# A change to a kernel

A Trainium2 kernel in raw Bass. Each change is traced through the code before it is run; then its result is given, and at the end why.

## The inputs

From the reference program:

~~~python
D_MODEL = 2048
BATCH = 1
SEQ = 256
DEPTH = 2
DEC_BATCH = 8
DEC_SEQ = 1
PAST_LEN = 2048
PAGE_SIZE = 128
N_A_LAYERS = DEPTH // 2
N_B_LAYERS = DEPTH - N_A_LAYERS
RMS_EPS = 1e-6
D_POOL = D_MODEL
POOL_WINDOWS = (2, 4, 8, 16)
N_POOL_GROUPS = len(POOL_WINDOWS)
POOL_GROUP_DIM = D_POOL // N_POOL_GROUPS
POOL_STATE = max(POOL_WINDOWS) - 1
HEAD_DIM = 128
DIL_PATTERNS = ((128, 1), (512, 4), (2048, 16))
N_DIL_GROUPS = len(DIL_PATTERNS)
HEADS_PER_GROUP = D_MODEL // 256
N_KV_HEADS = HEADS_PER_GROUP // 2
KV_DIM = N_KV_HEADS * HEAD_DIM
DIL_BLOCK = 128
MAX_WINDOW = max(w for w, _ in DIL_PATTERNS)
N_MEM = 256
MEM_HEADS = 4
MEM_HEAD_DIM = 128
MEM_DIM = MEM_HEADS * MEM_HEAD_DIM
D_FF = -(-8 * D_MODEL // (3 * 256)) * 256
kernel_name = 'yoco_pool_dilated_mem_decoder_step'
~~~

The reference program's inputs, by name, type and shape:

~~~text
x_prompt: float32 [1, 256, 2048]
x_sample: float32 [8, 1, 2048]
mem_prompt: float32 [1, 256, 2048]
state_pool: float32 [1, 8, 15, 2048]
cache_win_k: float32 [8, 2048, 4, 128]
cache_win_v: float32 [8, 2048, 4, 128]
cache_mem_k: float32 [2, 8, 256, 4, 128]
cache_mem_v: float32 [2, 8, 256, 4, 128]
norm_mix: float32 [2, 2048]
norm_mem_q: float32 [2, 2048]
norm_mem_kv: float32 [2, 2048]
norm_ffn: float32 [2, 2048]
pool_w_in: float32 [1, 2048, 2048]
pool_w_group: float32 [1, 4, 512, 512]
pool_scale: float32 [1, 2048]
pool_w_out: float32 [1, 2048, 2048]
norm_kv: float32 [2048]
w_k_shared: float32 [2048, 512]
w_v_shared: float32 [2048, 512]
dil_w_q: float32 [1, 2048, 3072]
dil_w_o: float32 [1, 1024, 2048]
mem_w_q: float32 [2, 2048, 512]
mem_w_k: float32 [2, 2048, 512]
mem_w_v: float32 [2, 2048, 512]
mem_w_o: float32 [2, 512, 2048]
ffn_w_gate: float32 [2, 2048, 5632]
ffn_w_up: float32 [2, 2048, 5632]
ffn_w_down: float32 [2, 5632, 2048]
norm_final: float32 [2048]
~~~

## The kernel

This version passes the check below. Parts that the changes do not touch are left out, as marked.

~~~python
from contextlib import ExitStack
import numpy as np
import concourse.bass as bass
from concourse import mybir
F32 = mybir.dt.float32
F32R = mybir.dt.float32r
ALU = mybir.AluOpType
ACT = mybir.ActivationFunctionType
AX = mybir.AxisListType
P = 128
D = 2048
DC = D // P
TP = 256
TS = 8
T = TP + TS
FF = 5632
FC = FF // P
MEMD = 512
NH_MEM = 4
KVH = 4
NG = 3
NH = 8
DILS = (1, 4, 16)
PAST = 2048
WIN_KEYS = 128
NST = 15
# ... lines 27 to 29 left out
BLK = 2048
NSPLIT = 4
PARTS = (16, 16, 12)
GAIN = {"memkv": (0, 16), "mix": (32, 48), "memq": (64, 80), "ffn": (96, 112), "kv": (128,), "final": (144,),
        "scale": (160,)}
PHASES = [
    ("memload0", 0, 2), ("memload1", 0, 1), ("xload", 0, 1), ("memload2", 0, 1),
    ("memv0", 4, 1), ("memk0", 4, 2), ("memv1", 4, 1), ("memk1", 4, 2),
    ("win", 16, 8), ("grp", 4, 8), ("wout", 16, 8),
# ... lines 39 to 45 stand in the diff
]
N0, G0 = {}, {}
_n = _g = 0
for _name, _nb, _ni in PHASES:
    N0[_name], G0[_name] = _n, _g
# ... lines 51 to 53 left out
TURN0, _t = {}, 0
for _name, _nb, _ni in PHASES:
    if _nb == 0:
        TURN0[_name] = _t
        _t += _ni
CACHED = [(("mem", 0), 7), (("mem", 1), 8), (("x", 0), 11), (("x", 1), 12), (("x", 2), 13), (("state", 0), 14)]
# ... lines 60 to 78 stand in the diff
XHI = {"memkv0": 0, "mix0": 1}
XS0 = {"memq0": 0, "ffn0": 16, "kv": 32, "mix1": 48, "memq1": 64, "ffn1": 80}
SIDE = {"xs": 0, "xt": 1, "st": 5, "vt": 7}
SQ0 = {"memq0": 0, "ffn0": 1, "kv": 2, "memq1": 3, "ffn1": 4, "final": 5}
STAT = {"mem": 1, "mix0": 2, "memq0": 3, "ffn0": 4, "kv": 5, "memq1": 6, "ffn1": 7, "final": 8}
def trunk(nc, a, o):
    (y_p, y_s, pool_p, pool_s, wk_p, wv_p, k_s, v_s, mem_k_p, mem_v_p) = o
    ctx = ExitStack()
    with ctx:
        def sb(name, shape, dt=F32):
            return ctx.enter_context(nc.sbuf_tensor(name, shape, dt))
        def sem(name):
            return ctx.enter_context(nc.semaphore(name))
        with nc.sbuf_tensor("whi", [P, NSPLIT, BLK], F32R) as whi:
            pass
        whi_flat = sb("whi_flat", [P, NSPLIT, BLK])
        with nc.sbuf_tensor("wlo", [P, NSPLIT, BLK], F32R) as wlo:
            pass
        raw = sb("raw", [P, NSPLIT, BLK])
        kx = sb("kx", [P, 2 * BLK])
        x = sb("x", [P, DC, T])
        with nc.sbuf_tensor("xs", [P, DC, 2, T], F32R) as xs:
            pass
        xs_flat = sb("xs_flat", [P, DC * 2 * T])
        with nc.sbuf_tensor("hA", [P, 8, 2, T], F32R) as hA:
            pass
        hA_flat = sb("hA_flat", [P, 8 * 2 * T])
        with nc.sbuf_tensor("hB", [P, 8, 2, T], F32R) as hB:
            pass
        att = sb("att", [P, 16 * T])
        mKT = sb("mKT", [P, 2, NH_MEM, TP])
        mV = sb("mV", [P, 2, 2, MEMD])
        kv_flat = sb("kv_flat", [P, KVH * T + 2 * MEMD])
        KT = kv_flat[:, 0:KVH * T].rearrange("p (h t) -> p h t", h=KVH)
        V = kv_flat[:, KVH * T:KVH * T + 2 * MEMD].rearrange("p (c k) -> p c k", c=2)
        mask = sb("mask", [P, NG, 2 * P])
        ident = sb("ident", [P, P])
# ... lines 116 to 121 left out
        small = sb("small", [P, 32])
        ssqc = sb("ssqc", [P, 6])
        memT = kx[:, :].rearrange("p (m t) -> p m t", m=DC)
# ... lines 125 to 146 stand in the diff
        upF = tmp[:, 4 * T:6 * T].rearrange("p (m t) -> p m t", m=2)
        UP = TP + 16
# ... lines 149 to 158 left out
        zF = xs_flat[:, 0:16 * T].rearrange("p (j m t) -> p j m t", j=8, m=2)
        gain_rows = att[:, 2048:2304]
# ... lines 161 to 182 stand in the diff
        ident_in, gains_in, mask_in = sem("ident_in"), sem("gains_in"), sem("mask_in")
        raw_in = [[sem(f"raw_in{i}_{half}") for half in range(2)] for i in range(NSPLIT)]
        hi_ready, lo_ready = sem("hi_ready"), sem("lo_ready")
        half_used = sem("half_used")
        turned = sem("turned")
        acc_free = sem("acc_free")
# ... lines 189 to 191 left out
        h_ready = sem("h_ready")
# ... lines 193 to 198 left out
        s_ready, s_free = sem("s_ready"), sem("s_free")
        nb_ready, e_ready, p_ready = sem("nb_ready"), sem("e_ready"), sem("p_ready")
        t_ready, pt_ready = sem("t_ready"), sem("pt_ready")
        o_ready, os_ready = sem("o_ready"), sem("os_ready")
        scored = sem("scored")
# ... lines 204 to 210 stand in the diff
        y_stored = sem("y_stored")
        stored = [sem("stored0"), sem("stored1")]
        out_done = sem("out_done")
        side_turned, side_free = sem("side_turned"), sem("side_free")
        vs_done = sem("vs_done")
        rows_staged = sem("rows_staged")
        vrep_in = sem("vrep_in")
        def counter():
            seen = {}
            def following(eng, which):
                seen[which.name] = seen.get(which.name, 0) + 1
                eng.wait_ge(which, seen[which.name])
# ... lines 223 to 227 left out
        def quad_block(w, i, k0=0):
# ... lines 229 to 265 left out
        def cached(key, j=0):
# ... lines 267 to 275 left out
            if key[0] == "state":
                return (mKT[:, 1, :, :], mV[:, 1, :, :])[j].rearrange("p c k -> p (c k)")
# ... lines 278 to 286 stand in the diff
            if kind == "mem":
                eng.dma_start(cached(key), a["mem_prompt"][0, i * P:(i + 1) * P, :]).then_inc(done, 16)
            elif key == ("x", 0):
                eng.dma_start(cached(key), a["x_prompt"][0, 0:P, :]).then_inc(done, 16)
# ... lines 291 to 294 left out
            elif kind == "state":
                rows = a["state_pool"][0].rearrange("b t c -> (b t) c")
                for j in range(2):
                    eng.dma_start(cached(key, j)[0:TS * NST, :], rows[:, 1024 * j:1024 * (j + 1)]).then_inc(done, 16)
            elif kind[0] == "m":
# ... lines 300 to 310 stand in the diff
            eng.wait_ge(raw_in[n % NSPLIT][half], more * 4 + 16 * (n // NSPLIT + 1))
        def half_block(buf, n, half):
# ... lines 313 to 317 left out
        def output_item(k):
            c, j = divmod(k, 2)
            rows, dst = (P, raw[:, c, :]) if c < 2 else (TS, att[0:TS, 0:D])
            g = G0["y"] + k
            banks = ab if c == 1 else acc
            at = 2 * j if c == 1 else 2 * (g % 2)
            src = banks[0:rows, at:at + 2, :].rearrange("p b c -> p (b c)")
            return rows, dst[:, 1024 * j:1024 * (j + 1)], src, Rc[0:rows, c:c + 1]
        block = ctx.enter_context(nc.Block())
# ... lines 327 to 334 stand in the diff
                        for i in (1, 3):
                            load_cached(eng, (f"mv{l}", i))
# ... lines 337 to 393 left out
        def _(eng):
# ... lines 395 to 402 left out
            def upto(n):
                while at[0] <= min(n, NBLOCKS - 1):
                    hi(at[0])
                    at[0] += 1
# ... lines 407 to 416 left out
            def softmax_exp(parts):
                following(eng, nb_ready)
                for out, in_, b, d in parts:
                    last = nc.scalar.activation(out, in_, ACT.Exp, bias=small[:, b:b + 1], scale=SCALE,
                                                accum_out=small[:, d:d + 1])
                last.then_inc(e_ready, 1)
# ... lines 423 to 426 left out
            def copy_item(g, out, in_):
                eng.wait_ge(acc_free, g)
                nc.scalar.copy(out, in_).then_inc(acc_free, 1)
# ... lines 430 to 592 left out
                    high_tiles("kv", 4 * q + 2 * j, G0["f0d2"] + 2 * q + j)
# ... lines 594 to 597 left out
            for m in range(0, DC, 2):
                if m % 8 == 0:
                    eng.wait_ge(half_used, 2 * (N0["vsh"] + 3 + m // 8))
# ... lines 601 to 606 stand in the diff
            for hp in range(4):
                for j in range(6):
                    upto(N0["dq"] + 6 * hp + j + 2)
                    if hp == 0 and j == 1:
                        side_copy(SIDE["vt"], V.rearrange("p c k -> p (c k)"))
# ... lines 612 to 642 stand in the diff
            memory_queries(1)
            mem_attention(1)
# ... lines 645 to 652 left out
            for k in range(1, 6, 2):
# ... lines 654 to 656 left out
                rows, dst, src, r = output_item(k)
                nc.scalar.activation(dst, src, ACT.Copy, scale=r).then_inc(y_out[1], 1)
        @block.tensor
        def _(eng):
            mm = nc.tensor.matmul
            following = counter()
            def block_ready(n, half, more=0):
                eng.wait_ge(lo_ready, more * 2 + (2 * n + half + 1))
            def item_free(g, more=0):
                if g >= 2:
                    eng.wait_ge(acc_free, more + (g - 1))
            def products(out, s, col, tile, first, last):
                hi_, lo_ = tile
                w_hi, w_lo = whi[:, s, col:col + P], wlo[:, s, col:col + P]
                mm(out, w_hi, hi_, start=first, stop=False)
                mm(out, w_hi, lo_, start=False, stop=False)
                return mm(out, w_lo, hi_, start=False, stop=last)
            def xtile(k, width=T):
                return xs[:, k, 0, 0:width], xs[:, k, 1, 0:width]
            def htile(k, width=T):
                h, k = (hA, k) if k < 8 else (hB, k - 8)
                return h[:, k, 0, 0:width], h[:, k, 1, 0:width]
            def xs_wait(gen):
                return lambda k: eng.wait_ge(xs_ready, 16 * GEN[gen] + k + 1)
# ... lines 681 to 699 left out
            def pair_phase(name, items, nb, tile, ready=None, width=T, after_first=None):
                for j in range(items):
                    pair_item(N0[name] + nb * j, G0[name] + j, nb, tile, ready if j == 0 else None, width=width,
                              after_first=after_first if j == 0 else None)
# ... lines 704 to 754 left out
            def turn_item(g, parts):
                item_free(g)
                for rows, j, n, src in parts:
                    last = nc.tensor.transpose(acc[0:rows, 2 * (g % 2) + j // 4, (j % 4) * P:(j % 4) * P + n],
                                               src, ident[0:src.shape[0], 0:src.shape[0]])
                last.then_inc(turned, 1)
# ... lines 761 to 876 left out
            hd = H0["dil"]
            def dil_scores(h):
                a_, hh, kv = (h // 2) % 2, h % 2, h // 2
                eng.wait_ge(acc_free, G0["dq"] + 3 * (h // 2) + 3)
                if h == 0:
# ... lines 882 to 971 stand in the diff
            eng.wait_ge(ident_in, 16)
# ... lines 973 to 1034 left out
            def turn_shared(k, of, g):
                eng.wait_ge(acc_free, g + 2)
                side_turn(SIDE[k], [(P, 4 * c + h, P, of[:, h, c * P:(c + 1) * P]) for c in range(2) for h in range(KVH)])
            def turn_shared_samples(k, of):
                side_turn(SIDE[k] + 1, [(TS, h, P, of[:, h, TP:T]) for h in range(KVH)])
# ... lines 1040 to 1058 stand in the diff
                g = G0["y"] + k
                if k == 1:
# ... lines 1061 to 1071 left out
                rows, t0 = (P, c * P) if c < 2 else (TS, TP)
# ... lines 1073 to 1078 left out
        def _(eng):
# ... lines 1080 to 1087 left out
            def upto(n):
                while at[0] <= min(n, NBLOCKS - 1):
                    lo(at[0])
                    at[0] += 1
# ... lines 1092 to 1305 left out
            def maxima(parts):
                for in_, c, ax in parts:
                    v.tensor_reduce(small[:, c + 8:c + 9], in_, ax, ALU.max)
                eng.drain()
                for i, (_, c, _) in enumerate(parts):
                    last = v.tensor_scalar(small[:, c:c + 1], small[:, c + 8:c + 9], -SCALE, None, ALU.mult)
                    if i == len(parts) - 1:
                        last.then_inc(nb_ready, 1)
            def inverses(c, n=2):
                following(eng, e_ready)
                v.reciprocal(small[:, c + 12:c + 12 + n], small[:, c + 4:c + 4 + n])
                eng.drain()
            def head_out(h, src):
                v.tensor_copy(hA[:, h, 0, 0:TP], src)
                eng.drain()
                v.tensor_tensor(hA[:, h, 1, 0:TP], src, hA[:, h, 0, 0:TP].bitcast(F32), ALU.subtract).then_inc(h_ready, 1)
            def samples_out(bank, heads, q):
                src = bank.rearrange("p (m r) -> p r m", r=32)[:, 0:heads, :]
                dst = [hA[:, 0:heads, part, TP + 4 * q:TP + 4 * q + 4] for part in range(2)]
                v.tensor_copy(dst[0], src)
                eng.drain()
                return v.tensor_tensor(dst[1], src, dst[0].bitcast(F32), ALU.subtract)
# ... lines 1328 to 1420 left out
            def ffn(l, gen):
                for part in range(3):
                    n, g, turns = N0[f"f{l}g{part}"], G0[f"f{l}g{part}"], PARTS[part] // 2
                    e0 = 22 * l + sum(PARTS[:part]) // 2
                    def turn(i, h, t):
                        first = part == 0 and isinstance(i, int)
# ... lines 1427 to 1436 left out
                        eng.drain()
                        block_used(n + 3, 4 * i)
                        v.tensor_tensor(upF, banks(g + 1), siluF, ALU.mult).then_inc(acc_free, 1)
# ... lines 1440 to 1445 stand in the diff
                        turn(0, hA, slice(0, 2))
                        first = 1
# ... lines 1448 to 1451 left out
                    if part < 2:
                        nd, gd = N0[f"f{l}d{part}"], G0[f"f{l}d{part}"]
                        with eng.Fori(0, 4) as i:
                            for j in range(2):
# ... lines 1456 to 1458 left out
                                dst = x[:, bass.ds(4 * i + 2 * j, 2), :]
# ... lines 1460 to 1490 left out
            for j in range(2):
# ... lines 1492 to 1495 left out
                        low_tiles("mix1", m)
# ... lines 1497 to 1499 left out
                v.tensor_tensor(VT[:, 2 * j:2 * j + 2, :], banks(G0["vsh"] + j), twice(R[:, :]), ALU.mult).then_inc(acc_free, 1)
            upto(N0["dq"] + 1)
            for m in range(DC // 2, DC, 2):
                low_tiles("mix1", m)
# ... lines 1504 to 1509 stand in the diff
                upper, lower = scores_of(h)
                S1 = upper.rearrange("p (g j) -> p g j", g=NG)
                S0 = lower.rearrange("p (g j) -> p g j", g=NG)
                v.tensor_tensor(S1, ab[:, 0:2, :].rearrange("p b (g j) -> p (b g) j", j=TP)[:, 0:NG, :], mask[:, :, :], ALU.add)
                v.tensor_tensor(S0, ab[:, 2, 0:384].rearrange("p (g j) -> p g j", g=NG), mask[:, :, P:2 * P], ALU.add).then_inc(s_free, 1)
                eng.drain()
            def dil_max(h):
                upper, lower = scores_of(h)
                c = 2 * (h == NH - 1)
                maxima([(upper, c, AX.X), (lower, c + 1, AX.X)])
            def dil_probabilities(h):
                upper, lower = scores_of(h)
                d = 2 * (h == NH - 1)
                inverses(d)
                for (src, w, o_) in ((upper, TP, 0), (lower, P, TP)):
                    v.tensor_tensor(Pn[:, o_:o_ + w], src[:, 0:w], src[:, w:2 * w], ALU.add)
                eng.drain()
                for (src, w, o_) in ((upper, TP, 0), (lower, P, TP)):
                    v.tensor_tensor(Pn[:, o_:o_ + w], Pn[:, o_:o_ + w], src[:, 2 * w:3 * w], ALU.add)
                eng.drain()
# ... lines 1530 to 1543 stand in the diff
                    upto(n + 2)
                    if j % 2:
                        block_used(n)
# ... lines 1547 to 1599 stand in the diff
                block_used(N0["do"] + j)
                add_x(G0["do"] + j, 2 * j)
# ... lines 1602 to 1608 left out
            for k in range(0, 6, 2):
                eng.wait_ge(turned, TURN0["y"] + k + 1)
                rows, dst, src, r = output_item(k)
                v.tensor_scalar(dst, src, r, None, ALU.mult).then_inc(y_out[0], 1)
        @block.gpsimd
        def _(eng):
# ... lines 1615 to 1626 left out
            def load_memory_rows(l):
# ... lines 1628 to 1631 left out
                eng.wait_ge(half_used, 2 * (N0[f"mq{l}"] + 4))
                for i in (0, 2):
                    load_cached(eng, (f"mv{l}", i))
            def load_first_keys(l):
                if l == 0:
# ... lines 1637 to 1643 stand in the diff
                return rows[32 * j + first:32 * j + first + n, :]
            def store_keys(dst, rows, done):
# ... lines 1646 to 1653 left out
            for j in range(4):
                src = [quadrant(ut_rows, j, r, n).rearrange("t (m d) -> t m d", d=32) for r, n in ((0, NST), (NST, TS))]
                dst = [rows.rearrange("t (m d) -> t m d", d=P)[:, :, 32 * j:32 * j + 32]
                       for rows in (pool_p[0, 0], pool_s[0, :, NST - 1, :])]
                for k in range(2):
                    eng.dma_start(dst[k], src[k]).then_inc(stored[j % 2], 16)
            eng.dma_start(pool_s[0, :, 0:NST - 1, :], a["state_pool"][0, :, 1:NST, :]).then_inc(out_done, 16)
            load_first_keys(0)
# ... lines 1662 to 1667 stand in the diff
            eng.wait_ge(rows_staged, 5)
            for j in range(4):
                eng.dma_start(k_s[:, 0, :, 32 * j:32 * j + 32],
                              quadrant(stage2, j, 32 - TS, TS)[:, 0:KVH * 32].rearrange("b (h d) -> b h d", h=KVH)).then_inc(stored[1], 16)
            eng.wait_ge(side_free, SIDE["vt"] + 1)
# ... lines 1673 to 1697 stand in the diff
            add_squares("ffn1")
            add_squares("final")
            eng.wait_ge(out_done, 16 * 4)
# ... lines 1701 to 1731 left out
~~~

## The check

Each version is built for the chip and then run in the instruction-level simulator with its race detector on. The run must end, and the outputs must be finite and agree with the reference within bounds. A version can fail by a data race, a semaphore race, a deadlock, NaN or inf, wrong values, a read of memory that it has not written, or a refusal by the build. The simulator fills memory that was never written with NaN and refuses most reads of bytes that still belong to an earlier tile. The race detector takes semaphore waits and drains, with what follows from them, as order. Queue order serves between TensorE's matmuls and transposes, except in the row-tile case below; on another engine it does not order a compute instruction's write after an earlier compute instruction's read, whatever the distance. It also counts as data races, when nothing orders them, two engines on one PSUM bank and 32-partition quadrant, reads included; two matmuls from different row tiles of one tiling mode into one bank and quadrant; and two Pool instructions in which different Q7 cores both read or both write the same 16 partitions, the cores being counted from each operand's start partition. A wait on an engine's compute instruction covers its earlier compute instructions. Most reads of SBUF or PSUM bytes last written under another tensor's name are refused, padding included.

## Change 1, to the kernel above

~~~diff
--- before.py
+++ after.py
@@ -39,7 +39,7 @@
     ("mq0", 4, 2), ("mo0", 4, 8),
     ("f0g0", 32, 16), ("f0d0", 16, 8), ("f0g1", 32, 16), ("f0d1", 16, 8), ("f0g2", 24, 12), ("f0d2", 12, 8),
     ("ksh", 4, 2), ("vsh", 4, 2),
-    ("dq", 24, 12), ("dk", 0, 16), ("do", 8, 8),
+    ("dq", 24, 12), ("do", 8, 8),
     ("mq1", 4, 2), ("mo1", 4, 8),
     ("f1g0", 32, 16), ("f1d0", 16, 8), ("f1g1", 32, 16), ("f1d1", 16, 8), ("f1g2", 24, 12), ("f1d2", 12, 8),
     ("y", 0, 6),
@@ -60,19 +60,17 @@
 for _l in range(2):
     CACHED += [((f"mk{_l}", i), s) for i, s in enumerate((9, 10, 5, 9))]
     CACHED += [((f"mv{_l}", i), s) for i, s in enumerate((0, 1, 2, 3))]
-    if _l == 0:
-        CACHED += [(("dk", b), 15 + b) for b in range(TS)]
-        CACHED += [(("dv", b), 15 + TS + b) for b in range(TS)]
 CACHED_SLOT = dict(CACHED)
-CACHED_LAND, _c = {}, [0] * 31
+CACHED_LAND, _c = {}, [0] * 15
 for _k, _s in CACHED:
-    _c[_s] += 48 if _k[0][0] == "d" else 32 if _k == ("state", 0) else 16
+    _c[_s] += 32 if _k == ("state", 0) else 16
     CACHED_LAND[_k] = _c[_s]
-H0 = {"p": 0, "z": 8, "m0": 16, "f0": 21, "dil": 43, "m1": 52, "f1": 57}
+H0 = {"p": 0, "z": 8, "m0": 16, "f0": 21, "dil": 43, "m1": 55, "f1": 60}
 GEN = {"memkv0": 0, "mix0": 1, "memq0": 2, "ffn0": 3, "kv": 4, "mix1": 5, "memq1": 6, "ffn1": 7}
-E0 = {"m0": 0, "dil": NH_MEM + 2, "m1": NH_MEM + 2 + NH + 2}
-SC0 = {"m0": 0, "dil": TS, "m1": 2 * TS}
-VU0 = {"m0": 0, "dil": TS, "m1": 2 * TS}
+E0 = {"m0": 0, "dil": NH_MEM + 2, "m1": NH_MEM + 2 + NH + KVH}
+SC0 = {"m0": 0, "dil": TS, "m1": TS + 4 * KVH}
+VU0 = {"m0": 0, "dil": TS, "m1": TS + 4 * KVH}
+VALUES_LAND = [64, 128, 192, 240]
 KT0 = {"m0": 0, "m1": TS}
 STORED = [64, 64, 128, 128, 192, 192]
 GAINS_IN = 16 * 7
@@ -125,22 +123,23 @@
         tmp = sb("tmp", [P, 2360])
         qd = att[:, 0:12 * T].rearrange("p (a g h t) -> p a g h t", a=2, g=NG, h=2)
         qm = att[:, 0:4 * T].rearrange("p (h t) -> p h t", h=NH_MEM)
-        def KTb(b):
-            home, at = ((att, 0), (kx, 0), (kx, 1548), (att, 1548))[b] if b < 4 else (xs_flat, (b - 4) * 1548)
-            return home[:, at:at + 1548].rearrange("p (k j) -> p k j", k=12)
-        def shared_rows(kind, b):
-            late = (N0["do"] + 2) % NSPLIT, (N0["do"] + 3) % NSPLIT
-            if kind == "dk":
-                if b in (1, 2):
-                    return kx[:, (b - 1) * 1548 + 12:b * 1548]
-                return whi_flat[:, late[0], 0:1536] if b == 3 else xs_flat[:, (b - 4) * 1548 + 12:(b - 3) * 1548]
-            if b < 3:
-                return (raw[:, late[0], 0:1536], whi_flat[:, late[1], 0:1536], raw[:, late[1], 0:1536])[b]
-            return xs_flat[:, 4 * 1548:4 * 1548 + 1536] if b == 3 else KTb(b - 4).rearrange("p k j -> p (k j)")[:, 0:1536]
+        NJ = P + 1
+        def sample_keys():
+            return kx[:, 0:TS * NG * NJ].rearrange("p (g b j) -> p g b j", g=NG, b=TS)
+        def sample_values_at(kv, g, b):
+            if kv == KVH - 1:
+                home, at = xs_flat, 1152 + g * 1024
+            elif g == 0:
+                home, at = (kx, TS * NG * NJ) if b < TS - 1 else (tmp, 2064 - (TS - 1) * P)
+            else:
+                home, at = ((mKT[:, 0].rearrange("p h t -> p (h t)"), mV[:, 0].rearrange("p c k -> p (c k)"))[g - 1], 0)
+            return home, at + b * P
+        rows_in, rows_turned = kx[:, 0:NG * MEMD], kx[:, NG * MEMD:2 * NG * MEMD]
+        k_turned = nc.dram_tensor("k_turned", (NG * MEMD, TS * P), F32, kind="Internal").ap()
         def KTm(b):
             home, at = ((kx, 0), (att, 4 * T), (kx, BLK), (hA_flat, 8 * T))[b // 2]
             return home[:, at + (b % 2) * 1024:at + (b % 2 + 1) * 1024].rearrange("p (h j) -> p h j", h=NH_MEM)
-        QzD = att[:, 3168:3936].rearrange("p (g b k h) -> p g b k h", g=NG, b=TS, k=KVH)
+        QzD = att[:, 3168:3552].rearrange("p (k g b c) -> p k g b c", k=KVH, g=NG, b=TS)
         QzM = att[:, 3936:4064].rearrange("p (b h c) -> p b h c", b=TS, h=NH_MEM)
         gateF = tmp[:, 0:2 * T].rearrange("p (m t) -> p m t", m=2)
         siluF = tmp[:, 2 * T:4 * T].rearrange("p (m t) -> p m t", m=2)
@@ -161,22 +160,23 @@
         VT = att[:, 2048:2048 + 4 * T].rearrange("p (h t) -> p h t", h=KVH)
         S = tmp[:, 0:1152]
         def scores_of(h):
-            return (kx[:, 3096:3864], xs_flat[:, 7744:8128]) if h == NH - 1 else (S[:, 0:768], S[:, 768:1152])
+            return (xs_flat[:, 0:768], xs_flat[:, 768:1152]) if h == NH - 1 else (S[:, 0:768], S[:, 768:1152])
         Pn = tmp[:, 1152:1536]
         PT = tmp[:, 1552:1936]
         Pm = tmp[:, 0:1024].rearrange("p (a q j) -> p a q j", a=2, q=2)
         PTm = tmp[:, 1024:1536].rearrange("p (k t) -> p k t", k=2)
-        PsD = tmp[:, 0:774].rearrange("p (b g j) -> p b g j", b=2, g=NG)
-        PsDf = tmp[:, 0:774].rearrange("p (b j) -> p b j", b=2)
-        PTzD = tmp[:, 776:1544].rearrange("p (g b k h) -> p g b k h", g=NG, b=TS, k=KVH)
+        PsDf = att[:, 3552:3552 + NG * NJ]
+        PsD = PsDf.rearrange("p (g j) -> p g j", g=NG)
+        PTzD = att[:, 3940:4036].rearrange("p (g b c) -> p g b c", g=NG, b=TS)
+        OsD = att[:, 4036:4164]
         PTzM = tmp[:, 1808:2064].rearrange("p (k b h c) -> p k b h c", k=2, b=TS, h=NH_MEM)
         Os = tmp[:, 1552:1808].rearrange("p (b d) -> p b d", b=2)
-        Vrep = tmp[:, 2064:2320].rearrange("p (b d) -> p b d", b=2)
         std = sb("std", [P, T])
         stdc = sb("stdc", [P, 3])
         sq = sb("sq", [P, 2, T])
         Vsm = sq[0:TS, :, :].rearrange("p m t -> p (m t)")[:, 0:MEMD]
         sq_flat = sq[:, :, :].rearrange("p m t -> p (m t)")
+        Vrep = sq_flat[:, 0:MEMD]
         PsM = sq[:, :, 0:TP]
         acc = ctx.enter_context(nc.psum_tensor("acc", [P, 4, 512], F32))
         ab = ctx.enter_context(nc.psum_tensor("ab", [P, 4, 512], F32))
@@ -204,7 +204,9 @@
         kt_ready, kt_free = sem("kt_ready"), sem("kt_free")
         qz_ready = sem("qz_ready")
         v_used = sem("v_used")
-        cached_in = [sem(f"cached_in{i}") for i in range(31)]
+        cached_in = [sem(f"cached_in{i}") for i in range(15)]
+        rows_landed, keys_blocked, keys_stored = sem("rows_landed"), sem("keys_blocked"), sem("keys_stored")
+        keys_landed, values_landed = sem("keys_landed"), sem("values_landed")
         y_ready = sem("y_ready")
         y_out = [sem("y_out0"), sem("y_out1")]
         rms_ready = sem("rms_ready")
@@ -278,9 +280,7 @@
             if key[0][0] == "m":
                 home, at = {5: (hA_flat, 8 * T), 9: (kv_flat, 0), 10: (kx, BLK)}.get(s, (xs_flat, s * BLK))
                 return home[:, at:at + BLK]
-            if key == ("dk", 0):
-                return (mKT[:, 0, 0:2, :], mKT[:, 0, 2:4, :])[j].rearrange("p h t -> p (h t)") if j < 2 else mV[:, 0, 0, :]
-            return shared_rows(*key)[:, j * MEMD:(j + 1) * MEMD]
+            raise KeyError(key)
         def load_cached(eng, key):
             kind, i = key
             done = cached_in[CACHED_SLOT[key]]
@@ -300,11 +300,6 @@
                 src = a["cache_mem_k" if kind[1] == "k" else "cache_mem_v"][int(kind[2]), 2 * i:2 * i + 2]
                 eng.dma_start(cached(key).rearrange("p (b k c) -> p b k c", b=2, k=2),
                               src.rearrange("b (k p) h d -> p b k (h d)", p=P)).then_inc(done, 16)
-            else:
-                src = a["cache_win_k" if kind == "dk" else "cache_win_v"][i].rearrange("t h d -> t (h d)")
-                for g, d in enumerate(DILS):
-                    rows = src[PAST - WIN_KEYS * d:PAST, :].rearrange("(p q) c -> p q c", q=d)[:, 0, :]
-                    eng.dma_start(cached(key, g), rows).then_inc(done, 16)
         def cached_landed(eng, key):
             eng.wait_ge(cached_in[CACHED_SLOT[key]], CACHED_LAND[key])
         def landed(eng, n, half, more=0):
@@ -327,8 +322,6 @@
         @block.sync
         def _(eng):
             def load_block(n):
-                if n == N0["do"] + 2:
-                    eng.wait_ge(v_used, VU0["dil"] + 4)
                 for l in range(2):
                     if n == N0[f"mo{l}"] + 3:
                         eng.wait_ge(half_used, 2 * (N0[f"mq{l}"] + 4))
@@ -601,6 +594,8 @@
                 high_tiles("mix1", m)
                 if m == 2:
                     upto(N0["dq"] + 1)
+            def dil_samples_exp():
+                softmax_exp([(PsDf, ab[:, 0, 0:NG * NJ], 16, 20)])
             def dil_exp(h):
                 c = 2 * (h == NH - 1)
                 softmax_exp([(part, part, c + i, 4 + c + i) for i, part in enumerate(scores_of(h))])
@@ -612,31 +607,12 @@
                         side_copy(SIDE["vt"] + 1, Vsm)
                     if hp and j in (0, 2):
                         dil_exp(2 * hp - 2 + j // 2)
-            gk = G0["dk"]
-            def dil_keys(b):
-                if b in (0, 3):
-                    eng.wait_ge(s_ready, NH_MEM + (NH - 2 if b == 0 else NH))
-                for part in range(2):
-                    g = gk + 2 * b + part
-                    eng.wait_ge(turned, TURN0["dk"] + 2 * b + part + 1)
-                    if part:
-                        nc.scalar.copy(KTb(b)[:, :, P].rearrange("p (g k) -> p g k", g=NG),
-                                       KT[:, :, TP + b].rearrange("p (o k) -> p o k", o=1).to_broadcast([P, NG, KVH]))
-                    copy_item(g, KTb(b)[:, 6 * part:6 * part + 6, 0:P],
-                              acc[:, 2 * (g % 2):2 * (g % 2) + 2, :].rearrange("p b (s c) -> p (b s) c", c=P)[:, 0:6, :])
-            def dil_samples_exp(q):
-                softmax_exp([(PsDf[:, q, :], ab[:, q, 0:387], 16 + q, 20 + q)])
-            dil_keys(0)
+                    if hp and j == 4:
+                        dil_samples_exp()
             dil_exp(6)
-            dil_keys(1)
-            dil_keys(2)
+            upto(N0["do"] + 2)
             dil_exp(7)
-            for b in range(3, 6):
-                dil_keys(b)
-            dil_samples_exp(0)
-            for b in range(6, TS):
-                dil_keys(b)
-            dil_samples_exp(1)
+            dil_samples_exp()
             for j in range(8):
                 upto(N0["do"] + min(j + 3, 9))
                 high_tiles("memq1", 2 * j, G0["do"] + j)
@@ -882,90 +858,98 @@
                     eng.wait_ge(side_free, SIDE["vt"] + 2)
                 else:
                     eng.wait_ge(s_free, h)
+                    if hh == 0:
+                        eng.wait_ge(e_ready, E0["dil"] + 3 * kv)
                 for g in range(NG):
                     mm(ab[:, g // 2, (g % 2) * TP:(g % 2 + 1) * TP], qd[:, a_, g, hh, P:TP], KT[:, kv, 0:TP],
                        start=True, stop=True)
                 for g in range(NG):
                     last = mm(ab[:, 2, g * P:(g + 1) * P], qd[:, a_, g, hh, 0:P], KT[:, kv, 0:P], start=True, stop=True)
                 last.then_inc(s_ready, 1)
+            def head_bank(h):
+                return 1 if h == NH - 1 else 3
+            def sample_bank(kv):
+                return 2 if kv == KVH - 1 else 3
             def dil_turn(h):
                 following(eng, p_ready)
-                if h:
-                    eng.wait_ge(h_ready, hd + h)
+                if h == NH - 1:
+                    eng.wait_ge(s_free, NH)
+                elif h:
+                    eng.wait_ge(h_ready, hd + h + h // 2)
                 for j, c in enumerate((TP, 0, P)):
-                    last = nc.tensor.transpose(ab[:, 3, j * P:(j + 1) * P], Pn[:, c:c + P], ident[:, :])
+                    last = nc.tensor.transpose(ab[:, head_bank(h), j * P:(j + 1) * P], Pn[:, c:c + P], ident[:, :])
                 last.then_inc(t_ready, 1)
             def dil_out(h):
                 following(eng, pt_ready)
                 v = slice((h // 2) * P, (h // 2 + 1) * P)
-                mm(ab[:, 3, 0:TP], V[:, 0, v], PT[:, 0:TP], start=True, stop=False)
-                mm(ab[:, 3, P:TP], V[:, 1, v], PT[:, TP:TP + P], start=False, stop=True).then_inc(o_ready, 1)
-            gk = G0["dk"]
-            def dil_turn_keys(b):
-                cached_landed(eng, ("dk", b))
-                for part in range(2):
-                    turn_item(gk + 2 * b + part, [(P, i, P, cached(("dk", b), j // 4)[:, (j % 4) * P:(j % 4 + 1) * P])
-                                                  for i, j in enumerate(range(6 * part, 6 * part + 6))])
-            def dil_sample_scores(q):
-                eng.wait_ge(acc_free, gk + 8 * q + 8)
-                if q == 0:
-                    eng.wait_ge(s_free, NH)
+                mm(ab[:, head_bank(h), 0:TP], V[:, 0, v], PT[:, 0:TP], start=True, stop=False)
+                mm(ab[:, head_bank(h), P:TP], V[:, 1, v], PT[:, TP:TP + P], start=False, stop=True).then_inc(o_ready, 1)
+            def dil_sample_scores(kv):
+                eng.wait_ge(s_free, 2 * kv + 2)
+                eng.wait_ge(keys_landed, 48 * (kv + 1))
                 for g in range(NG):
-                    for kv in range(KVH):
-                        for b in range(4 * q, 4 * q + 4):
-                            r = 32 * (b % 4)
-                            last = mm(ab[r:r + NH, q, g * 129:(g + 1) * 129], QzD[:, g, b, kv, :], KTb(b)[:, KVH * g + kv, :],
-                                      start=g == kv == 0, stop=kv == KVH - 1, skip_group_check=True)
-                            if g == NG - 1 and kv == KVH - 1:
+                    for q in range(2):
+                        for i in range(4):
+                            b = 4 * q + i
+                            last = mm(ab[32 * i:32 * i + 4, 0, g * NJ:(g + 1) * NJ], QzD[:, kv, g, b, :], sample_keys()[:, g, b, :],
+                                      start=g == q == 0, stop=q == 1, skip_group_check=True)
+                            if g == NG - 1 and q == 1:
                                 last.then_inc(scored, 1)
-            def dil_turn_samples(q):
+            def dil_turn_samples(kv):
                 following(eng, p_ready)
+                if kv < KVH - 1:
+                    eng.wait_ge(h_ready, hd + 3 * kv + 2)
                 for g in range(NG):
-                    last = nc.tensor.transpose(ab[:, 2, g * P:(g + 1) * P], PsD[:, q, g, 0:P], ident[:, :])
+                    last = nc.tensor.transpose(ab[:, sample_bank(kv), g * P:(g + 1) * P], PsD[:, g, 0:P], ident[:, :])
                 last.then_inc(t_ready, 1)
-            def dil_sample_values(q, between=None):
+            def dil_sample_values(kv):
                 following(eng, pt_ready)
-                if q == 0:
-                    eng.wait_ge(h_ready, hd + NH)
+                eng.wait_ge(values_landed, VALUES_LAND[kv])
                 for g in range(NG):
-                    for kv in range(KVH):
-                        for b in range(4 * q, 4 * q + 4):
-                            if g == kv == 0:
-                                cached_landed(eng, ("dv", b))
-                            r = 32 * (b % 4)
-                            last = mm(ab[r:r + NH, (3, 0)[q], 0:P], PTzD[:, g, b, kv, :],
-                                      cached(("dv", b), g)[:, kv * P:(kv + 1) * P], start=g == kv == 0,
-                                      stop=g == NG - 1 and kv == KVH - 1)
-                            if g == NG - 1 and kv == KVH - 1:
+                    for q in range(2):
+                        for i in range(4):
+                            b = 4 * q + i
+                            home, at = sample_values_at(kv, g, b)
+                            last = mm(ab[32 * i:32 * i + 4, sample_bank(kv), 0:P], PTzD[:, g, b, :], home[:, at:at + P], start=g == q == 0, stop=g == NG - 1 and q == 1)
+                            if g == NG - 1 and q == 1:
                                 last.then_inc(v_used, 1)
-                    if g == 1 and between is not None:
-                        between()
-            def dil_turn_outputs(q):
+            def dil_turn_outputs(kv):
                 following(eng, os_ready)
-                nc.tensor.transpose(acc[:, q, 0:P], Os[:, q, :], ident[:, :]).then_inc(t_ready, 1)
+                nc.tensor.transpose(ab[:, sample_bank(kv), P:2 * P], OsD, ident[:, :]).then_inc(t_ready, 1)
+            def out_products(j, k0, k1, used=0):
+                n, g = N0["do"] + j, G0["do"] + j
+                if k0 == 0:
+                    item_free(g)
+                for k in range(k0, k1):
+                    if k % 4 == 0:
+                        block_ready(n, k // 4)
+                    for m in range(2):
+                        last = products(acc[:, 2 * (g % 2) + m, 0:T], n % NSPLIT, k * 256 + m * P, htile(k), k == 0, k == 7)
+                if used:
+                    last.then_inc(half_used, used)
             def dil_last():
+                eng.wait_ge(h_ready, hd + 6)
+                out_products(0, 0, 4, 1)
                 dil_scores(6)
-                dil_turn_keys(0)
+                dil_turn_samples(2)
+                out_products(1, 0, 4)
+                dil_sample_values(2)
                 dil_scores(7)
-                dil_turn_keys(1)
-                dil_turn_keys(2)
+                dil_turn_outputs(2)
                 dil_turn(6)
-                dil_turn_keys(3)
+                eng.wait_ge(h_ready, hd + 9)
+                out_products(0, 4, 6)
+                dil_sample_scores(3)
                 dil_out(6)
-                dil_turn_keys(4)
                 dil_turn(7)
-                dil_sample_scores(0)
+                out_products(1, 4, 6)
                 dil_out(7)
-                dil_turn_keys(5)
-                dil_turn_keys(6)
-                dil_turn_samples(0)
-                dil_turn_keys(7)
-                dil_sample_scores(1)
-                dil_sample_values(0)
-                dil_turn_samples(1)
-                dil_turn_outputs(0)
-                dil_sample_values(1)
-                dil_turn_outputs(1)
+                dil_turn_samples(3)
+                dil_sample_values(3)
+                dil_turn_outputs(3)
+                eng.wait_ge(h_ready, hd + 12)
+                out_products(0, 6, 8, 2)
+                out_products(1, 6, 8, 1)
             eng.wait_ge(ones_ready, 1)
             for i in range(12):
                 mm(acc[:, 3, 0:P], ones[:, :], ones[:, :], start=True, stop=True)
@@ -1040,19 +1024,24 @@
             values = {0: lambda: turn_shared("vt", VT, G0["vsh"]), 2: lambda: turn_shared_samples("vt", VT)}
             pair_item(N0["vsh"], G0["vsh"], 2, xtile)
             pair_item(N0["vsh"] + 2, G0["vsh"] + 1, 2, xtile)
-            steps = [lambda h: dil_scores(h), lambda h: dil_scores(h + 1), lambda h: dil_turn(h), lambda h: dil_out(h),
-                     lambda h: dil_turn(h + 1), lambda h: dil_out(h + 1)]
+            def dil_pair(hp):
+                h, kv = 2 * hp - 2, hp - 1
+                values_done = kv > 0
+                items = [{1: lambda: (dil_scores(h), dil_turn_samples(kv - 1) if values_done else None),
+                          2: lambda: dil_sample_values(kv - 1) if values_done else None,
+                          3: lambda: dil_scores(h + 1)},
+                         {0: lambda: dil_turn_outputs(kv - 1) if values_done else None,
+                          1: lambda: dil_turn(h), 3: lambda: dil_out(h)},
+                         {0: lambda: dil_sample_scores(kv), 1: lambda: dil_turn(h + 1), 3: lambda: dil_out(h + 1)}]
+                return items
             for hp in range(4):
+                between = dil_pair(hp) if hp else [values, None, None]
                 for g in range(NG):
                     n, gi = N0["dq"] + 6 * hp + 2 * g, G0["dq"] + 3 * hp + g
-                    first = (lambda hp=hp, g=g: steps[2 * g](2 * hp - 2)) if hp else None
-                    pair_item(n, gi, 2, xtile, xs_wait("mix1") if hp == g == 0 else None, after_first=first,
-                              halves=values if hp == g == 0 else None)
-                    if hp:
-                        steps[2 * g + 1](2 * hp - 2)
+                    pair_item(n, gi, 2, xtile, xs_wait("mix1") if hp == g == 0 else None, halves=between[g])
             dil_last()
-            eng.wait_ge(h_ready, hd + NH + 1)
-            pair_phase("do", 8, 1, htile)
+            for j in range(2, 8):
+                pair_item(N0["do"] + j, G0["do"] + j, 1, htile)
             mem_layer(1)
             for k in range(6):
                 c, j = divmod(k, 2)
@@ -1440,6 +1429,9 @@
                         eng.drain()
                         split_h(h, t, upF)
                         eng.drain()
+                        if l == 0 and part == 1:
+                            eng.wait_ge(rows_landed, 48 * i + 48)
+                            v.transpose(rows_turned, rows_in).then_inc(keys_blocked, 1)
                     upto(n + 1)
                     first = 0
                     if part == 0:
@@ -1504,6 +1496,7 @@
             eng.wait_ge(stored[0], STORED[4])
             eng.wait_ge(stored[1], STORED[5])
             v.memset(QzD, 0.0)
+            v.memset(PTzD, 0.0)
             eng.drain()
             def dil_masked(h):
                 following(eng, s_ready)
@@ -1530,14 +1523,65 @@
                 for i, (w, o_) in enumerate(((TP, 0), (P, TP))):
                     last = v.tensor_scalar(Pn[:, o_:o_ + w], Pn[:, o_:o_ + w], small[:, 12 + d + i:13 + d + i], None, ALU.mult)
                 last.then_inc(p_ready, 1)
-            def dil_turned():
+            def dil_turned(bank=3):
                 following(eng, t_ready)
-                v.tensor_copy(PT[:, :], ab[:, 3, 0:384]).then_inc(pt_ready, 1)
+                v.tensor_copy(PT[:, :], ab[:, bank, 0:384]).then_inc(pt_ready, 1)
             def dil_finish(h):
                 following(eng, o_ready)
-                head_out(h, ab[:, 3, 0:TP])
-            steps = [lambda h: (dil_masked(h), dil_max(h), dil_probabilities(h)), lambda h: None,
-                     lambda h: (dil_turned(), dil_masked(h + 1), dil_max(h + 1), dil_probabilities(h + 1)), lambda h: dil_finish(h), lambda h: dil_turned(), lambda h: dil_finish(h + 1)]
+                head_out(h, ab[:, 1 if h == NH - 1 else 3, 0:TP])
+            def dil_samples_max():
+                eng.wait_ge(scored, SC0["dil"] + 4 * sampled[0] + 4)
+                sampled[0] += 1
+                maxima([(ab[:, 0, 0:NG * NJ], 16, AX.X)])
+            def dil_samples_probabilities():
+                inverses(16, 1)
+                v.tensor_scalar(PsDf, PsDf, small[:, 28:29], None, ALU.mult).then_inc(p_ready, 1)
+                eng.drain()
+                v.tensor_reduce(small[:, 18:19], PsD[:, :, P], AX.X, ALU.add)
+            def dil_samples_turned(bank=3):
+                following(eng, t_ready)
+                cols = ab[:, bank, 0:NG * P].rearrange("p (g i r) -> p g i r", g=NG, r=32)
+                for q in range(2):
+                    last = v.tensor_copy(PTzD[:, :, 4 * q:4 * q + 4, 2 * q:2 * q + 2], cols[:, :, :, 2 * q:2 * q + 2])
+                last.then_inc(pt_ready, 1)
+            def dil_samples_rows(kv, bank=3):
+                if kv == 0:
+                    eng.wait_ge(vrep_in, 16 * TS)
+                eng.wait_ge(v_used, VU0["dil"] + 4 * kv + 4)
+                v.scalar_tensor_tensor(out=OsD, in0=Vrep[:, kv * P:(kv + 1) * P], scalar=small[:, 18:19],
+                                       in1=ab[:, bank, 0:P], op0=ALU.mult, op1=ALU.add).then_inc(os_ready, 1)
+            def dil_samples_out(kv, bank=3):
+                following(eng, t_ready)
+                src = ab[:, bank, P:2 * P].rearrange("p (i q h) -> p q h i", q=16, h=2)[:, 0:2]
+                dst = [hA[:, 2 * kv:2 * kv + 2, part, TP:T].rearrange("p h (q i) -> p q h i", q=2) for part in range(2)]
+                v.tensor_copy(dst[0], src)
+                eng.drain()
+                v.tensor_tensor(dst[1], src, dst[0].bitcast(F32), ALU.subtract).then_inc(h_ready, 1)
+            def dil_step(j, h, kv):
+                if j == 0:
+                    dil_masked(h)
+                    dil_max(h)
+                    if kv:
+                        dil_samples_turned()
+                    dil_probabilities(h)
+                if j == 1 and kv:
+                    dil_samples_rows(kv - 1)
+                if j == 2:
+                    if kv:
+                        dil_samples_out(kv - 1)
+                    dil_turned()
+                    dil_masked(h + 1)
+                    dil_max(h + 1)
+                    dil_probabilities(h + 1)
+                if j == 3:
+                    dil_finish(h)
+                if j == 4:
+                    dil_samples_max()
+                    dil_turned()
+                if j == 5:
+                    dil_finish(h + 1)
+                    dil_samples_probabilities()
+            sampled = [0]
             for hp in range(4):
                 for j in range(6):
                     n, g = N0["dq"] + 6 * hp + j, G0["dq"] + 3 * hp + j // 2
@@ -1547,53 +1591,32 @@
                         dst = qd[:, hp % 2, j // 2]
                         v.tensor_tensor(dst, banks(g), twice(R[:, :]), ALU.mult).then_inc(acc_free, 1)
                         eng.drain()
-                        v.tensor_copy(QzD[:, j // 2, :, hp, 2 * hp:2 * hp + 2], dst[:, :, TP:T].rearrange("p h b -> p b h"))
+                        for q in range(2):
+                            v.tensor_copy(QzD[:, hp, j // 2, 4 * q:4 * q + 4, 2 * q:2 * q + 2],
+                                          dst[:, :, TP + 4 * q:TP + 4 * q + 4].rearrange("p h b -> p b h"))
+                    if j == 5:
+                        v.tensor_copy(sample_keys()[:, :, :, P],
+                                      KT[:, hp, TP:T].rearrange("p (o b) -> p o b", o=1).to_broadcast([P, NG, TS]))
                     if hp:
-                        steps[j](2 * hp - 2)
-            def dil_samples_max(q):
-                eng.wait_ge(scored, SC0["dil"] + 4 * q + 4)
-                maxima([(ab[:, q, 0:387], 16 + q, AX.X)])
-            def dil_samples_probabilities(q):
-                inverses(16 + q, 1)
-                v.tensor_scalar(PsDf[:, q, :], PsDf[:, q, :], small[:, 28 + q:29 + q], None, ALU.mult).then_inc(p_ready, 1)
-                eng.drain()
-                v.tensor_reduce(small[:, 8 + q:9 + q], PsD[:, q, :, P], AX.X, ALU.add)
-            def dil_samples_turned(q):
-                following(eng, t_ready)
-                cols = ab[:, 2, 0:3 * P].rearrange("p (g m r) -> p g m r", g=NG, r=32)
-                dst = PTzD.rearrange("p g b k h -> p g b (k h)")
-                for c in range(2):
-                    last = v.tensor_copy(dst[:, :, 4 * q:4 * q + 4, c::NH + 2], cols[:, :, :, c:NH:2])
-                last.then_inc(pt_ready, 1)
-            def dil_samples_rows(q):
-                eng.wait_ge(v_used, VU0["dil"] + 4 * q + 4)
-                v.scalar_tensor_tensor(out=Os[:, q, :], in0=Vrep[:, q, :], scalar=small[:, 8 + q:9 + q],
-                                       in1=ab[:, (3, 0)[q], 0:P], op0=ALU.mult, op1=ALU.add).then_inc(os_ready, 1)
+                        dil_step(j, 2 * hp - 2, hp - 1)
             dil_masked(6)
             dil_max(6)
+            dil_samples_turned()
+            dil_probabilities(6)
             dil_masked(7)
-            dil_probabilities(6)
             dil_max(7)
+            dil_samples_rows(2)
+            dil_samples_out(2)
             dil_turned()
+            dil_samples_max()
+            dil_probabilities(7)
             dil_finish(6)
-            dil_probabilities(7)
-            dil_turned()
-            v.memset(PTzD, 0.0)
-            eng.drain()
-            dil_samples_max(0)
+            dil_turned(1)
+            dil_samples_probabilities()
             dil_finish(7)
-            dil_samples_probabilities(0)
-            dil_samples_turned(0)
-            dil_samples_max(1)
-            dil_samples_probabilities(1)
-            eng.wait_ge(vrep_in, 16 * TS)
-            dil_samples_rows(0)
-            dil_samples_turned(1)
-            following(eng, t_ready)
-            samples_out(acc[:, 0, 0:P], NH, 0)
-            dil_samples_rows(1)
-            following(eng, t_ready)
-            samples_out(acc[:, 1, 0:P], NH, 1).then_inc(h_ready, 1)
+            dil_samples_turned(2)
+            dil_samples_rows(3, 2)
+            dil_samples_out(3, 2)
             eng.drain()
             upto(N0["do"] + 2)
             for j in range(8):
@@ -1637,7 +1660,7 @@
                     eng.wait_ge(stored[0], STORED[2])
                     eng.wait_ge(stored[1], STORED[3])
                 else:
-                    eng.wait_ge(half_used, 2 * N0["do"] + 1)
+                    eng.wait_ge(h_ready, H0["m1"])
                 for i in range(2):
                     load_cached(eng, (f"mk{l}", i))
             def quadrant(rows, j, first=0, n=32):
@@ -1662,6 +1685,32 @@
             add_squares("memq0")
             load_memory_rows(0)
             add_squares("ffn0")
+            def natural_rows(of, g, cols, b):
+                return of[b, PAST - WIN_KEYS * DILS[g]:PAST].rearrange("(p q) h d -> p q (h d)", q=DILS[g])[:, 0, cols]
+            for b in range(TS):
+                if b:
+                    eng.wait_ge(keys_stored, 64 * b)
+                for g in range(NG):
+                    eng.dma_start(rows_in[:, g * MEMD:(g + 1) * MEMD], natural_rows(a["cache_win_k"], g, slice(0, MEMD), b)).then_inc(rows_landed, 16)
+                eng.wait_ge(keys_blocked, b + 1)
+                for j in range(4):
+                    dst = k_turned.rearrange("(x t) (b j s) -> t b j x s", t=32, j=4, s=32)[:, b, j]
+                    eng.dma_start(dst, quadrant(rows_turned, j).rearrange("t (x s) -> t x s", s=32)).then_inc(keys_stored, 16)
+            def load_keys(kv):
+                for g in range(NG):
+                    src = k_turned[g * MEMD + kv * P:g * MEMD + (kv + 1) * P, :].rearrange("p (b j) -> p b j", j=P)
+                    eng.dma_start(sample_keys()[:, g, :, 0:P], src).then_inc(keys_landed, 16)
+            def load_values(kv):
+                for g, d in enumerate(DILS):
+                    src = a["cache_win_v"][:, PAST - WIN_KEYS * d:PAST, kv, :].rearrange("b (p q) d -> p q b d", q=d)[:, 0]
+                    for b0, b1 in ((0, TS - 1), (TS - 1, TS)) if g == 0 and kv < KVH - 1 else ((0, TS),):
+                        home, at = sample_values_at(kv, g, b0)
+                        eng.dma_start(home[:, at:at + (b1 - b0) * P].rearrange("p (b d) -> p b d", d=P),
+                                      src[:, b0:b1]).then_inc(values_landed, 16)
+            eng.wait_ge(keys_stored, 64 * TS)
+            load_keys(0)
+            eng.wait_ge(out_done, 16 * 3)
+            load_values(0)
             add_squares("kv")
             eng.wait_ge(rows_staged, 4)
             store_keys(wk_p[0], stage, stored[0])
@@ -1673,25 +1722,19 @@
             eng.dma_start(wv_p[0].rearrange("(c p) h d -> p c (h d)", p=P), V[:, :, :]).then_inc(out_done, 16)
             eng.wait_ge(side_free, SIDE["vt"] + 2)
             eng.dma_start(v_s.rearrange("b t h d -> (b t) (h d)"), Vsm).then_inc(vs_done, 16)
-            load_cached(eng, ("dk", 0))
-            eng.wait_ge(scored, SC0["m0"] + TS)
-            for b in (1, 2):
-                load_cached(eng, ("dk", b))
             eng.wait_ge(vs_done, 16)
             for b in range(TS):
-                r = 32 * (b % 4)
-                dst = Vrep[r:r + NH, b // 4, :]
-                src = v_s[b, 0].rearrange("k (o d) -> k o d", o=1).to_broadcast([KVH, 2, P])
-                eng.dma_start(dst, src).then_inc(vrep_in, 16)
-            eng.wait_ge(half_used, 2 * (N0["do"] - 1))
-            for key in (("dk", 3), ("dv", 0)):
-                load_cached(eng, key)
-            eng.wait_ge(half_used, 2 * N0["do"])
-            for key in [("dk", b) for b in range(4, TS)] + [("dv", b) for b in range(1, 4)]:
-                load_cached(eng, key)
-            eng.wait_ge(scored, SC0["dil"] + 4)
-            for b in range(4, TS):
-                load_cached(eng, ("dv", b))
+                r = 32 * (b % 4) + 2 * (b // 4)
+                src = v_s[b, 0].rearrange("(o k) d -> o (k d)", o=1).to_broadcast([2, MEMD])
+                eng.dma_start(Vrep[r:r + 2, :], src).then_inc(vrep_in, 16)
+            for kv in range(KVH - 1):
+                eng.wait_ge(scored, SC0["dil"] + 4 * kv + 4)
+                load_keys(kv + 1)
+                if kv < KVH - 2:
+                    eng.wait_ge(v_used, VU0["dil"] + 4 * kv + 4)
+                else:
+                    eng.wait_ge(half_used, 2 * (N0["do"] - 1))
+                load_values(kv + 1)
             load_first_keys(1)
             add_squares("memq1")
             load_memory_rows(1)
~~~

### Trace

1. Hunks in order.
- PHASES drops "dk". The cached "dk"/"dv" slots go (31 to 15). H0, E0, SC0 and VU0 change, and VALUES_LAND = [64, 128, 192, 240] is new.
- KTb and shared_rows become sample_keys (kx), sample_values_at (kx, tmp, mKT, mV, xs_flat), rows_in/rows_turned (kx) and DRAM k_turned. QzD, PsD, PTzD, OsD, Vrep and scores_of(7) move.
- New semaphores: rows_landed, keys_blocked, keys_stored, keys_landed, values_landed.
- Sync loses its v_used wait. ACT loses the key copies and gains one sample exp per pair.
- PE works on samples per kv head, and the first two "do" items are interleaved in dil_last.
- DVE transposes cached rows in ffn 0, part 1, and has new dil_step and tail.
- Pool turns keys through DRAM, then load_keys/load_values per kv.

2. Sizes. sample_keys takes 8\*3\*129 = 3096 of kx's 4096. Group-0 values for b = 0..6 sit at 3096..3992, and b = 7 in tmp 2064..2192 of 2360. mKT[:, 0] and mV[:, 0] hold 1024 each. In att, qd ends at 3168, QzD at 3552, PsDf at 3939, PTzD is 3940..4036 and OsD ends at 4164 of 4224. All fit without overlap.

3. Does the key turning recycle kx safely? Trip b = 0: three loads bring rows_landed to 48; DVE waits 48\*0+48, transposes, keys_blocked becomes 1; four stores bring keys_stored to 64. Trip 1 waits 64 before reloading. Trip 7 ends at 384, 8 and 512. Each wait needs the full total issued so far. The 32x32 blocks put row 32j+s, channel 32x+t at [32j+t, 32x+s], and the store sends that to k_turned row 32x+t, column 128b+32j+s. Correct. `keys_stored, 64 * TS` precedes load_keys(0).

4. Does the KT column P of sample_keys race? DVE writes it at j = 5 of each hp. At hp = 1, j = 4, samples_max has waited for scored SC0+4, so scores(0) is done. PE scores(kv) waits s_free 2\*kv+2, incremented by dil_masked(2kv+1), after that column and QzD. Ordered both ways. load_keys(kv+1) waits the same scored total.

5. Does h_ready still count? DVE order: heads 0, 1; sample 0 (3); heads 2, 3 (5); sample 1 (6); heads 4, 5 (8); sample 2 (9); heads 6, 7 (11); sample 3 (12). dil_turn waits h + h//2: 1, 3, 4, 6, 7, 9 for h = 1..6. turn_samples waits 2, 5, 8. The out products wait 6, 9, 12 for tiles 0-3, 4-5, 6-7. H0["m1"] = 43+12 = 55. All agree.

6. Do the `following` orders agree? For hp = 2, PE turns samples(0), outputs(0), head 2, head 3; DVE consumes t_ready as samples_turned, samples_out, turned, turned. p_ready runs prob(0), prob(1), sample(0) against turn(0), turn(1), turn_samples(0). e_ready gains 3 per pair, matching E0+3\*kv. In the tail, max 6, 7, sample meets exp 6, 7, sample. No cycle appears.

7. PSUM. Sample scores accumulate q = 0, 1 in rows 32i..32i+3 of bank 0; `start=g == q == 0` clears the bits once per quadrant, so later columns overwrite and q = 1 adds, as the Trainium skill's PSUM page states. Bank 0 is reused only after e_ready. Banks 1 and 2 for head 7 and sample 3 follow s_free 8. Untouched rows hold older finite scores. half_used in dil_last gains 1, 2, 1 = 4 for two blocks, each after its halves are read.

8. Does load_values(3) overwrite xs tiles still being read? It waits `half_used, 2 * (N0["do"] - 1)`, which leaves the last dq block running. That block holds k = 8..15, tile k starting at 528k, so it reads from 4224 up. The values lie at 1152..4224 and scores_of(7) at 0..1152, both in tiles 0..7, read by the block before. No overlap.

9. Vrep now shares sq with Vsm. Pool waits vs_done 16 after storing Vsm, then writes Vrep rows 32i+2q..+2 from v_s. vrep_in 128 is waited before the first use. The other rows were written earlier under the same tensor name. This closes.

10. values_landed is one counter for four batches: kv = 0, 1, 2 give 4 DMAs each (64), kv = 3 gives 3 (48). PE waits 64, 128, 192, 240. Can a later batch fill an earlier wait? load_values(1) follows `v_used, VU0["dil"] + 4`, after PE's wait for 64. load_values(2) follows v_used +8, after the wait for 128.

11. For kv = 2 the loop takes the else branch: `scored` SC0+12, load_keys(3), `half_used` 2\*(N0["do"]-1), load_values(3). PE raises both within the hp = 3 items, before dil_last. The wait for 192 stands in dil_sample_values(2), inside dil_last. So load_values(3) may be issued while load_values(2) is in flight. Three DMAs of batch 2 give 128+48 = 176, and 16 from batch 3 reach 192 with one batch 2 DMA still landing.

12. Does anything else order batch 2 before batch 3? Between them Pool waits only on scored and half_used; PE had passed only values_landed 128 before raising these. Both batches go through Pool's queue, but the Trainium skill's DMA page says two DMAs through the same engine are not ordered, and warns that two in flight on one semaphore can satisfy a wait early. The question stays open in the printed code: different increments can meet the wait for 192.

13. The same overlap on keys_landed does not arise, since each load_keys follows scored, which follows PE's own wait. out_done 48 precedes the wv_p store, so that wait is unambiguous if the omitted stores supply the other two increments; those lines are left out.

14. Weighing: layout, counts and bank use close. The standing fault is the wait `VALUES_LAND[2]` = 192, which increments of load_values(3) can help meet. It does not depend on actual timing for an ordering check, and its consequence would be PE reading unlanded value rows. A semaphore race is the expected first report, with a data race on those values the nearest alternative.

Verdict before the run: it fails with a semaphore race (chance of passing: 17 in 100).

### Result

The version failed with a semaphore race.

~~~text
SemaphoreRace: PE (I-10015) waits for semaphore $164 values_landed >= 192, which can be met by Pool (I-16514) (incremented it to 144), Pool (I-16515) (incremented it to 160), Pool (I-16516) (incremented it to 176), Pool (I-16517) (incremented it to 192) and also by Pool (I-16514) (incremented it to 144), Pool (I-16515) (incremented it to 160), Pool (I-16516) (incremented it to 176), Pool (I-16517) (incremented it to 192), Pool (I-16525) (incremented it to 240): on hardware the wait may pass after either.
~~~

## Trying a fix

Steps 11 and 12 found it: PE's wait in `dil_sample_values(2)` is the message's 192. With 128 landed, Pool's I-16514 to I-16517 are the four DMAs of `load_values(2)` and I-16525 is one of the three of `load_values(3)`. One cure is to issue that second batch only once the first has landed.

~~~diff
--- before.py
+++ after.py
@@ -1735,4 +1735,5 @@
                 else:
                     eng.wait_ge(half_used, 2 * (N0["do"] - 1))
+                    eng.wait_ge(values_landed, VALUES_LAND[kv])
                 load_values(kv + 1)
             load_first_keys(1)
~~~

At kv = 2 Pool now waits for 192, all increments issued so far, so the increments of `load_values(3)` follow those PE's wait counts and cannot stand in for one. The four DMAs of `load_values(2)` need nothing later from Pool or PE, so no cycle arises. No space or count changes. The remaining risk is a fault in the large rewrite that this report hid, such as a reused tile or bank in the tail. Chance of passing: 68 in 100.

The patched version passed the check.

The pass confirms that waiting for batch 2 before issuing batch 3 is enough under the check; the patched version was not run on a chip. The patch cures the fault. It gives up the overlap of those two batches and holds back Pool's later work, though no part of the change. Waiting there for `v_used` at `VU0["dil"] + 12` would also order the issue after PE's wait, but later.

## Why change 1 failed

For a wait for at least a count, an uncounted increment is safe when ordered after the wait, or after the increments which that wait counted; `half_used` gives neither. The message applies this rule, and the Trainium skill's DMA page agrees: two DMAs in flight on one semaphore can fill a count before the earlier data has landed. Before the change each "dk" and "dv" row set had its own slot of `cached_in`. A chip could therefore read value rows too early; not run.

The trace in hindsight. The forecast was right. Steps 10 to 12 decided it. Step 4 spells out only hp = 1; hp = 0 needs no such wait, since no sample scores come before its write, and hp = 2 and 3 follow in the same way. Step 9 leaves out one detail: partitions 4 to 7 of `Vrep`, which no `Vrep` row load writes, hold rows of `Vsm`; they are written under the same tensor name, so its conclusion is unchanged. Step 13 rested on left-out lines for `out_done`. The patched version keeps the layouts, PSUM banks, key turning and `half_used` wait of steps 2 to 9, and the check reports nothing against them. Step 14's alternative, a data race on the values, was not reported.

To carry over. When several DMA batches share one cumulative semaphore and a consumer waits for the count of an earlier batch, check that the issue of the next batch is ordered after the landing of that earlier batch, or on something raised after the consumer's wait for it; a wait that only frees the destination buffer gives neither.
